# A change to a kernel

A Trainium2 kernel in Tile. Each change is traced through the code before it is run; then its result is given, and at the end why.

## The inputs

From the reference program:

~~~python
D_MODEL = 1024
BATCH = 1
SEQ = 512
DEPTH = 2
D_MIX = D_MODEL
SB_HEAD_DIM = 64
SB_HEADS = (D_MIX // 2) // SB_HEAD_DIM
SB_WIDTH = SB_HEADS * SB_HEAD_DIM
SB_BLOCK = 128
GLA_HEADS = 4
GLA_DV = (D_MIX // 2) // GLA_HEADS
GLA_DK = GLA_DV // 2
GLA_K_WIDTH = GLA_HEADS * GLA_DK
GLA_V_WIDTH = GLA_HEADS * GLA_DV
GLA_RANK = 16
GLA_GATE_NORM = 16.0
GLA_CHUNK = 64
D_IN_PROJ = 3 * SB_WIDTH + 2 * GLA_K_WIDTH + 2 * GLA_V_WIDTH + GLA_RANK
N_GROUPS = 4
EXPERTS_PER_GROUP = 8
TOP_K_IN_GROUP = 2
D_EXPERT = 256
N_MOD = 6
EPS = 1e-6
kernel_name = "hybrid_sb_gla_hmoe_adaln"
_drawn_inputs = setup_inputs
def setup_inputs(seed: int = 0) -> dict:
    key = jax.random.key(seed)
    ks = jax.random.split(key, 20)
    f32 = jnp.float32
    nrm = lambda k, shape, s: jax.random.normal(k, shape, f32) * s
    L, D = DEPTH, D_MODEL
    return {
        "x": nrm(ks[0], (BATCH, SEQ, D), 1.0),
        "c": nrm(ks[1], (BATCH, D), 1.0),
        "w_ada": nrm(ks[2], (L, D, N_MOD * D), 0.5 * D ** -0.5),
        "b_ada": nrm(ks[3], (L, N_MOD * D), 0.02),
        "norm_mix": 1.0 + nrm(ks[4], (L, D), 0.02),
        "norm_ffn": 1.0 + nrm(ks[5], (L, D), 0.02),
        "w_in": nrm(ks[6], (L, D, D_IN_PROJ), D ** -0.5),
        "w_gk2": nrm(ks[7], (L, GLA_RANK, GLA_K_WIDTH), GLA_RANK ** -0.5),
        "b_gk": 2.0 + nrm(ks[8], (L, GLA_K_WIDTH), 0.1),
        "q_gain": 1.0 + nrm(ks[9], (L, SB_HEAD_DIM), 0.02),
        "k_gain": 1.0 + nrm(ks[10], (L, SB_HEAD_DIM), 0.02),
        "gla_gain": 1.0 + nrm(ks[11], (L, GLA_DV), 0.02),
        "w_out": nrm(ks[12], (L, D_MIX, D), D_MIX ** -0.5),
        "w_router_grp": nrm(ks[13], (L, D, N_GROUPS), D ** -0.5),
        "b_router_grp": nrm(ks[14], (L, N_GROUPS), 0.01),
        "w_router_exp": nrm(ks[15], (L, D, N_GROUPS * EXPERTS_PER_GROUP), D ** -0.5),
        "b_router_exp": nrm(ks[16], (L, N_GROUPS * EXPERTS_PER_GROUP), 0.01),
        "w_gate": nrm(ks[17], (L, N_GROUPS, EXPERTS_PER_GROUP, D, D_EXPERT), D ** -0.5),
        "w_up": nrm(ks[18], (L, N_GROUPS, EXPERTS_PER_GROUP, D, D_EXPERT), D ** -0.5),
        "w_down": nrm(ks[19], (L, N_GROUPS, EXPERTS_PER_GROUP, D_EXPERT, D), D_EXPERT ** -0.5),
    }
def setup_inputs(seed=0):
    import zlib
    import numpy as np
    out = dict(_drawn_inputs(seed))
    spreads = {}
    factors = {'norm_mix': 4.057,
     'norm_ffn': 3.149,
     'b_gk': 3.142,
     'q_gain': 8.0,
     'k_gain': 7.466,
     'gla_gain': 7.547,
     'b_router_grp': 5.635,
     'b_router_exp': 4.292}
    for name, (base, spread) in spreads.items():
        noise = np.random.default_rng([zlib.crc32(name.encode()), seed]).standard_normal(out[name].shape)
        drawn = base * np.exp(spread * noise) if base else spread * noise
        out[name] = __import__('jax').numpy.asarray(drawn.astype(out[name].dtype))
    for name, factor in factors.items():
        out[name] = (out[name] * factor).astype(out[name].dtype)
    return out
~~~

## The kernel

This version passes the check below. Parts that the changes do not touch are left out, as marked.

~~~python
import math
from contextlib import ExitStack
import concourse.bass as bass
import concourse.tile as tile
from concourse import mybir
from concourse.bass import ds
from concourse._compat import with_exitstack
F = mybir.dt.float32
R = mybir.dt.float32r
BF = mybir.dt.bfloat16
I32 = mybir.dt.int32
U32 = mybir.dt.uint32
AF = mybir.ActivationFunctionType
OP = mybir.AluOpType
AX = mybir.AxisListType
PSUM = bass.MemoryType.PSUM
D, S, L = 1024, 512, 2
P = 128
NT, KT = S // P, D // P
EPS = 1e-6
SBW, GKW, GVW, RANK, NIN = 512, 256, 512, 16, 3088
NE, FE, CAP = 32, 256, 64
NX = 16
@with_exitstack
def hybrid_decoder_kernel(ctx, tc, x, c, w_ada, b_ada, norm_mix, norm_ffn, w_in, w_gk2, b_gk, q_gain,
# ... lines 26 to 28 left out
    const = ctx.enter_context(tc.tile_pool(name="const", bufs=1))
    tiny = ctx.enter_context(tc.tile_pool(name="tiny", bufs=2))
    dram = ctx.enter_context(tc.tile_pool(name="dram", bufs=1, space=bass.MemoryType.DRAM))
    V, A, G, T, SY = nc.vector, nc.scalar, nc.gpsimd, nc.tensor, nc.sync
    def slots(pool, tag, bufs, size):
        def get(shape, dt=F, name=None):
            n = 2 if dt == BF else 4
            for d in shape[1:]:
                n *= d
            assert n <= size, (tag, shape)
            return pool.tile(shape, dt, name=name or tag, tag=tag, bufs=bufs)
        return get
# ... lines 41 to 44 left out
    def psum_pool(name):
        if psum[0]:
            psum[0].__exit__(None, None, None)
        psum[:] = [tc.tile_pool(name=name, bufs=1, space=PSUM, reuse_waits="tile")]
        psum.append(psum[0].__enter__())
    def bank(name, tag, bufs, shape=None):
        return psum[1].tile(shape or [P, 512], F, name=name, tag=tag, bufs=bufs)
    def acc(name="acc"):
        return bank(name, "acc", 4)
    def att(name="att"):
        return bank(name, "att", 3)
    def misc(name="misc", shape=None):
        return bank(name, "misc", 1, shape)
    def mm(o, a, b, start, stop):
        T.matmul(o, a, b, start=start, stop=stop, skip_group_check=True)
    def pm(o, a, b, start, stop):
        tc.keep_in_program_order(T.matmul(o, a, b, start=start, stop=stop, skip_group_check=True))
    def keep_warm(b, n):
        ps = bank("warm", "y", 2)
        for _ in range(n):
            pm(ps[:, 0:b.shape[-1]], ident, b, True, True)
    def kept_dma(eng, o, a):
        tc.keep_in_program_order(eng.dma_start(o, a))
    def along(src, offset, n):
        return bass.AP(tensor=src.tensor, offset=src.offset + offset, ap=[[0, P], [1, n]])
    def split(src, hi, lo, eng=V):
        A.activation(hi, src, AF.Copy)
        eng.tensor_tensor(lo, src, hi.bitcast(F), op=OP.subtract)
    def rsqrt(o, a, eps, eng=A):
        V.tensor_scalar(a, a, eps, None, op0=OP.add)
        t = tiny.tile(list(o.shape), F, name="newton")
        if eng is A:
            A.activation(t, a, AF.Ln)
            A.activation(o, t, AF.Exp, scale=-0.5)
        else:
            tc.keep_in_program_order(eng.tensor_tensor(o, a, neg_half[:, 0:o.shape[1]], op=OP.pow))
        V.tensor_tensor(t, o, o, op=OP.mult)
        V.scalar_tensor_tensor(t, t, -0.5, a, op0=OP.mult, op1=OP.mult)
        V.scalar_tensor_tensor(o, t, 1.5, o, op0=OP.add, op1=OP.mult)
    def load_x(src, eng):
        xt = []
        v = src.rearrange("(t p) d -> p t d", p=P)
        for i in range(2):
            t = xq([P, 2, D], name="x")
            eng.dma_start(t, v[:, 2 * i:2 * i + 2])
            xt.append(t)
        return xt
    def dump(name, ap):
        if dbg is not None and name in dbg:
            SY.dma_start(dbg[name], ap)
    ints = gts([P, D], I32, name="ints")
    jp_i = ints[:, 0:128]
    G.iota(jp_i, pattern=[[1, P]], base=0, channel_multiplier=-1)
    jp = ints[:, 512:640].bitcast(F)
    V.tensor_copy(jp, jp_i)
    ident = const.tile([P, P], F, name="ident")
    V.tensor_scalar(ident, jp, 0.0, None, op0=OP.is_equal)
    nU = const.tile([P, P], R, name="nU")
    V.tensor_scalar(nU, jp, 0.0, -1.0, op0=OP.is_le, op1=OP.mult)
    n1 = const.tile([P, P], R, name="n1")
    V.tensor_scalar(n1, jp, 0.0, -1.0, op0=OP.mult, op1=OP.add)
    after = const.tile([P, P], F, name="after")
    V.tensor_scalar(after, jp, 0.0, None, op0=OP.is_gt)
    negm = const.tile([P, P], F, name="negm")
    V.tensor_scalar(negm, jp, 0.0, -30000.0, op0=OP.is_le, op1=OP.mult)
    ones = const.tile([P, P], F, name="ones")
    V.memset(ones, 1.0)
    neg_half = const.tile([P, NT], F, name="neg_half")
    V.memset(neg_half, -0.5)
    after_b = const.tile([P, P], BF, name="after_b")
    V.tensor_copy(after_b, after)
    ones_b = const.tile([P, P], BF, name="ones_b")
    V.memset(ones_b, 1.0)
    glam = const.tile([P, P], F, name="glam")
    V.tensor_scalar(glam, jp, 0.0, None, op0=OP.is_ge)
# ... lines 120 to 124 left out
    io_i = ints[:, 128:384]
    G.iota(io_i, pattern=[[1, 256]], base=0, channel_multiplier=0)
    iota = const.tile([P, 256], F, name="iota")
    V.tensor_copy(iota, io_i)
    iota16, iota144 = const.tile([P, 8], F, name="iota16"), const.tile([P, NE], F, name="iota144")
    V.tensor_scalar(iota16, iota[:, 0:8], -16.0, None, op0=OP.add)
    V.tensor_scalar(iota144, iota[:, 0:NE], -144.0, None, op0=OP.add)
    tok_i = ints[:, 407:407 + NT]
    G.iota(tok_i, pattern=[[P, NT]], base=1, channel_multiplier=1)
    tok = const.tile([P, NT], F, name="tok")
    V.tensor_copy(tok, tok_i)
    sid_i = ints[:, 384:400]
    G.iota(sid_i, pattern=[[P, NE // 2]], base=0, channel_multiplier=1)
    sid = const.tile([P, NE // 2], F, name="sid")
    V.tensor_scalar(sid, sid_i, -1.0, None, op0=OP.mult)
    thr_i = ints[:, 400:407]
    G.iota(thr_i, pattern=[[CAP, 7]], base=CAP, channel_multiplier=0)
    thr = const.tile([P, 7], F, name="thr")
    V.tensor_copy(thr, thr_i)
    reset = const.tile([P, 8, 64], BF, name="reset")
    V.memset(reset, 1.0)
    V.memset(reset[:, :, 0:1], 0.0)
    cT = const.tile([P, KT], F, name="cT")
    SY.dma_start(cT, c.rearrange("o (p k) -> p (o k)", k=KT))
    def load_rows():
        rows = rowt[0]([100, P], name="rows")
        for l in range(L):
            for i in range(2):
                r = 32 * l + 16 * i
                kept_dma(SY, rows[r:r + 16], b_ada[l, 3 * D * i:3 * D * i + 2 * D].rearrange("(r p) -> r p", p=P))
        kept_dma(SY, rows[64:80], norm_mix.rearrange("l (k p) -> (l k) p", p=P))
        kept_dma(SY, rows[80:96], norm_ffn.rearrange("l (k p) -> (l k) p", p=P))
        kept_dma(SY, rows[96:100], b_gk.rearrange("l (g p) -> (l g) p", p=P))
        ps = misc("cols")
        T.transpose(ps[:, 0:100], rows, ident[0:100, 0:100])
        V.tensor_copy(cols, ps[:, 0:100])
    def log_exp():
        tc.keep_in_program_order(A.preload_act_table_set("natural_log_exp_and_others"))
    log_exp()
    cs = ints[:, 640:896].bitcast(F).rearrange("p (k m) -> p k m", k=KT)
    ct1 = const.tile([P, KT], F, name="ct1")
    A.activation(ct1, cT, AF.Exp, scale=-1.0)
    A.activation(ct1, ct1, AF.Ln, bias=1.0)
    A.activation(ct1, ct1, AF.Exp, scale=-1.0)
    tc.keep_in_program_order(V.tensor_tensor(ct1, ct1, cT, op=OP.mult))
    V.tensor_copy(cs, ct1[:, :, None].to_broadcast([P, KT, 32]))
    xs = dram.tile([S, D], F, name="xs")
    xg = dram.tile([S, D], F, name="xg")
    mod = [const.tile([P, 6, KT], F, name=f"mod{l}") for l in range(L)]
    gates, gms, rowt = {}, {}, {}
    cols = const.tile([P, 100], F, name="cols")
# ... lines 176 to 178 left out
    halves = {}
    def ada(l, c0, n, raw, bank, at, tails=None):
        vec, half = c0 // D, c0 % D // 512
        src = w_ada[l].rearrange("(p k) n -> p k n", k=KT)
# ... lines 183 to 189 left out
        row = rowt[at]([P, n], name="row")
# ... lines 191 to 221 left out
    def modulation(l, vec, k, ps):
        ffn, scale = vec // 3, vec % 3
        m = mod[l][:, 2 * ffn + 1 - scale, k]
        V.tensor_tensor(m, ps[:, 0:k.stop - k.start], bias_r[:, l, 2 * ffn + scale, k], op=OP.add)
        if scale:
            V.scalar_tensor_tensor(m, m, 1.0, norm_r[:, ffn, l, k], op0=OP.add, op1=OP.mult)
            V.tensor_scalar(m, m, math.sqrt(D), None, op0=OP.mult)
    def tail(l, vec, rows, bank):
        ps = bank("sums")
# ... lines 231 to 233 left out
        v = dram.tile([2, 512], F, name=f"sums{l}{vec}")
        G.dma_start(v, rows[1][0::64])
        yield
        kp = const.tile([KT, P], F, name="kp", tag="kp")
# ... lines 238 to 240 left out
        ps = bank("modT")
# ... lines 242 to 244 left out
    def square(ss, xt, tt, q):
        junk = small([P, 512], BF, name="junk")
        A.activation(junk, xt[tt // 2][:, tt % 2, 512 * q:512 * q + 512], AF.Square, accum_out=ss[:, q, tt:tt + 1])
    def inv_rms(ss, eng=A):
        rs = tiny.tile([P, NT], F, name="rs")
        sm = tiny.tile([P, NT], F, name="sm")
        V.tensor_tensor(sm, ss[:, 0], ss[:, 1], op=OP.add)
        rsqrt(rs, sm, D * EPS, eng)
        return rs
    def mixer(l, xt, ss, x_src, pool, later):
# ... lines 255 to 263 left out
        s2 = slots(pool, "s2", 4, 2048)
# ... lines 265 to 283 left out
        gain = const.tile([P, 2], F, name="gain", tag="gain")
# ... lines 285 to 288 left out
        glag = const.tile([P, P], F, name="glag", tag="glag")
        G.dma_start(glag, along(gla_gain, l * P, P))
        wg2 = const.tile([RANK, GKW], F, name="wg2", tag="wg2")
        G.dma_start(wg2, w_gk2[l])
        lrT = const.tile([RANK, S], F, name="lrT", tag="lrT")
# ... lines 294 to 297 left out
        pin = tiny.tile([P, 1], F, name="pin")
        A.copy(pin, ss[:, 0, 0:1])
        tc.keep_in_program_order(A.preload_act_table_set("natural_log_exp_and_others"))
        rs = inv_rms(ss, G if l else A)
        xn = []
        for tt in range(NT):
# ... lines 304 to 311 left out
        def transposed(k):
            for g in first.get(k, ()):
                for _ in g:
                    pass
            ps = att("hT")
            for tt in range(NT):
                T.transpose(ps[:, P * tt:P * tt + P], xn[tt][:, P * k:P * k + P], ident)
            hf = s2([P, S], name="hf")
            V.tensor_scalar(hf, ps, mod[l][:, 0, k:k + 1], mod[l][:, 1, k:k + 1], op0=OP.mult, op1=OP.add)
            split(hf, hh[k // 4][:, k % 4], hl[k // 4][:, k % 4])
        mixt = {}
        def mixed(i):
            if i // 2 not in mixt:
                if i // 2 == 3:
                    t = htx([P, 2, 2, S], R, name="mixhl")
                    mixt[3] = (t[:, 0], t[:, 1])
                else:
                    mixt[i // 2] = (mixs([P, 2, S], R, name="mixh"), mixs([P, 2, S], R, name="mixl"))
            h, lo = mixt[i // 2]
            return h[:, i % 2], lo[:, i % 2]
# ... lines 332 to 334 left out
        def advance():
            c = chains.pop(0)
            if next(c, "end") != "end":
                chains.append(c)
        def project(cols, n, nb, finish, feature=False, lead=False):
            held, parts, banks = {}, {}, []
            def load(k):
                if k % 2 == 0:
                    if lead and k:
                        for g in first.get(k, ()):
                            next(g)
                    t = raw([P, 2, n], name="raw")
                    at = 0
                    for start, w in cols:
                        SY.dma_start(t[:, :, at:at + w], wv[:, k:k + 2, start:start + w])
                        at += w
                    held[k], held[k + 1] = t[:, 0], t[:, 1]
            def prep(k):
                if lead:
                    transposed(k)
                parts[k] = [whl([P, n], R, name="whl") for _ in range(2)]
                split(held.pop(k), *parts[k], G if k % 3 else V)
# ... lines 357 to 376 left out
        def sb_qk(g):
            def finish(banks):
                qk = sbq[g] = xq([P, NT, 8, 64], name="qk")
                so = tiny.tile([P, NT, 8], F, name="sqk")
                ss = tiny.tile([P, NT, 8], F, name="ssq")
# ... lines 382 to 392 left out
        def sb_v(g):
            n = 256 + RANK * g
            def finish(banks):
# ... lines 396 to 399 left out
                if g:
                    lr = tiny.tile([P, NT, RANK], F, name="lr")
# ... lines 402 to 410 left out
        def sb_attend(g):
# ... lines 412 to 483 left out
            seg = [(0, 2, 0, 0), (1, 1, 128, 128), (2, 0, 256, 256), (3, 0, 384, 128)]
            def values(pr):
                v = sbv[g]
                po = misc("pv")
                for n, (j, u, q0, c0) in enumerate(seg):
                    for i in range(2):
                        hd = 2 * pr + i
                        mm(po[64 * i:64 * i + 64, q0:512], v[:, j, 64 * hd:64 * hd + 64],
                           kept[hd][4][u][:, c0:c0 + 512 - q0], n == 0, n == 3)
                split(po, *mixed(2 * g + pr))
                done.add(2 * g + pr)
# ... lines 495 to 513 left out
        def gla_gates(g, q, k):
# ... lines 515 to 528 left out
            dec = tiny.tile([P, 8], F, name="dec")
# ... lines 530 to 541 left out
        def gla_qk(g):
            def finish(banks):
                q = gl([P, S], name="gq")
                k = gl([P, S], name="gk")
                A.copy(q, banks[0])
                V.tensor_copy(k, banks[1])
                chains.append(gla_gates(g, q, k))
            project([(3 * SBW + P * g, P), (3 * SBW + GKW + P * g, P)], 256, 2, finish, feature=True)
        def gla_vr(g):
            def finish(banks):
                gv = val([P, NT, 2, P], name="gv")
                gr = val([P, NT, 2, P], name="gr")
                for tt in range(NT):
                    A.copy(gv[:, tt].rearrange("p h d -> p (h d)"), banks[tt][:, 0:256])
                    V.tensor_copy(gr[:, tt].rearrange("p h d -> p (h d)"), banks[tt][:, 256:512])
                gvr[g] = (gv, gr)
                chains.append(gla_attend(g))
            project([(3 * SBW + 2 * GKW + 256 * g, 256), (3 * SBW + 2 * GKW + GVW + 256 * g, 256)], 512, NT, finish)
        def gla_attend(g):
# ... lines 561 to 606 left out
            for h in range(2):
# ... lines 608 to 617 left out
                so, ss = tiny.tile([P, NT], F, name="oso"), tiny.tile([P, NT], F, name="oss")
# ... lines 619 to 635 left out
            def load(n):
                if n % 2 == 0:
                    t = raw([P, 2, 512], name="raw")
                    SY.dma_start(t, wo[:, ks[n]:ks[n] + 2, cols])
                    held[n], held[n + 1], held[n, "raw"] = t[:, 0], t[:, 1], t
            def prep(n):
                if not xr:
                    xr.extend(load_x(x_src, G))
                if n % 2 == 0:
                    t = held[n, "raw"]
                    G.tensor_tensor(t, t, gates[l, 2][:, None, cols].to_broadcast([P, 2, 512]), op=OP.mult)
                parts[n] = (whl([P, 512], R, name="wh"), whl([P, 512], R, name="wl"))
                split(held.pop(n), *parts[n], G if n % 2 else V)
            def product(n, tt):
                mh, ml = mixed(ks[n])
                wh, wl = parts[n]
                t = slice(P * tt, P * tt + P)
                for j, (a, m) in enumerate(((mh[:, t], wh), (mh[:, t], wl), (ml[:, t], wh))):
                    mm(banks[tt], a, m, n == 0 and j == 0, n == len(ks) - 1 and j == 2)
            def add(tt):
                xc = xr[tt // 2][:, tt % 2, cols]
                V.tensor_tensor(xc, banks[tt], xc, op=OP.add)
                if ks[-1] == KT - 1:
                    square(ss, xr, tt, cch)
# ... lines 660 to 695 left out
        ss = tiny.tile([P, 2, NT], F, name="ss")
        for i, (weight, _, _, run) in enumerate(steps):
# ... lines 698 to 715 left out
        for _ in later:
            pass
        return xr, ss
    route = {}
    def router_weights(l, s2):
        for i in (2, 3):
            v = dram.tile([D], F, name=f"mod{l}{i}")
            G.dma_start(v.rearrange("(k p) -> p k", p=P), mod[l][:, i])
            G.dma_start(mod[l][:, i + 2], v.rearrange("(p k) -> p k", k=KT))
        wr = const.tile([P, KT, 36], F, name="wr", tag="wr")
        kept_dma(G, wr[:, :, 0:4], w_router_grp[l].rearrange("(k p) n -> p k n", p=P))
        kept_dma(G, wr[:, :, 4:36], w_router_exp[l].rearrange("(k p) n -> p k n", p=P))
        lc = const.tile([P, 36], F, name="lc", tag="lc")
        kept_dma(G, lc[:, 0:4], along(b_router_grp, l * 4, 4))
        kept_dma(G, lc[:, 4:36], along(b_router_exp, l * 32, 32))
        t = s2([P, KT, 36], name="lc")
        V.tensor_tensor(t, wr, mod[l][:, 3, :, None].to_broadcast([P, KT, 36]), op=OP.mult)
        sums = s2([P, 36], name="lcs")
        V.reduce_sum(sums, t.rearrange("p k e -> p e k"), axis=AX.X)
        ps = misc("lc")
        mm(ps[:, 0:36], ones, sums, True, True)
        V.tensor_tensor(lc, ps[:, 0:36], lc, op=OP.add)
        V.tensor_tensor(wr, wr, mod[l][:, 2, :, None].to_broadcast([P, KT, 36]), op=OP.mult)
        route[l] = [wr, lc, None]
    def logits(l, xt, ks, s2):
        wr, lc, lg = route[l]
        if lg is None:
            lg = route[l][2] = misc("lg", [P, NT, 36])
        for k in ks:
            ps = att("xT")
            for tt in range(NT):
                T.transpose(ps[:, P * tt:P * tt + P], xt[tt // 2][:, tt % 2, P * k:P * k + P], ident)
            t = s2([P, S], name="xT")
            (A.copy if k % 2 else V.tensor_copy)(t, ps)
            for tt in range(NT):
                mm(lg[:, tt], t[:, P * tt:P * tt + P], wr[:, k], tt == 0 and k == 0, k == KT - 1)
    def logits_of(l, xt, tt, s2):
        wr, lc, lg = route[l]
        ps = att("xT")
        for k in range(4, KT):
            T.transpose(ps[:, P * (k - 4):P * (k - 3)], xt[tt // 2][:, tt % 2, P * k:P * k + P], ident)
        t = s2([P, S], name="xT")
        (A.copy if tt % 2 else V.tensor_copy)(t, ps)
        for k in range(4, KT):
            mm(lg[:, tt], t[:, P * (k - 4):P * (k - 3)], wr[:, k], False, k == KT - 1)
    def moe(l, xt, ss, pool):
        wgu = slots(pool, "wgu", 5, 16384)
        wd = slots(pool, "wd", 4, 8192)
        g4 = slots(pool, "gT", 3, 4096)
        rows_ = slots(pool, "rows", 4, 4096)
        ot = slots(pool, "o", 2, 2048)
        ohl = slots(pool, "ohl", 4, 2048)
        ohs = slots(pool, "ohT", 1, 2048)
        s2 = slots(pool, "s2", 2, 2048)
        s1 = slots(pool, "s1", 4, 1024)
        queue = [(0, 0), (0, 1), (0, 2), (0, 3), (1, 0), (1, 1), (0, 4), (1, 2), (1, 3)]
        for i in range(0, NE, 2):
            queue += [(0, e) for e in (i + 5, i + 6) if e < NE] + [(1, e) for e in (i + 4, i + 5) if e < NE]
        loaded = {}
        def load_expert(which, src):
            if which:
                t = wd([P, 2048], name="wd")
                SY.dma_start(t, src(w_down).rearrange("(p k) n -> p (k n)", p=P))
            else:
                t = wgu([P, 2, 2048], name="wgu")
                for h, w in enumerate((w_gate, w_up)):
                    SY.dma_start(t[:, h], src(w).rearrange("(p k) n -> p (k n)", p=P))
            return t
        def load_weights(n):
            for _ in range(min(n, len(queue))):
                w, e = queue.pop(0)
                loaded[w, e] = load_expert(w, lambda src: src[l, e // 8, e % 8])
        load_weights(9)
        wr, lc, lg = route.pop(l)
        rs = inv_rms(ss)
        for tt in range(NT):
            xn = rows_([P, KT, P], name="xn")
            A.activation(xn, xt[tt // 2][:, tt % 2].rearrange("t (p k) -> t k p", k=KT), AF.Copy, scale=rs[:, tt:tt + 1])
            kept_dma(G, xg[P * tt:P * tt + P, :], xn.rearrange("t k p -> t (k p)"))
        def t3(n, name, dt=F):
            return pool.tile([P, NT, n], dt, name=name)
        def b3(ap, n):
            return ap.to_broadcast([P, NT, n])
        def ib(n, src=iota):
            return src[:, None, 0:n].to_broadcast([P, NT, n])
        lo = t3(36, "lo")
        for tt in range(NT):
            V.scalar_tensor_tensor(lo[:, tt], lg[:, tt], rs[:, tt:tt + 1], lc, op0=OP.mult, op1=OP.add)
        dump(f"lo{l}", lo)
        psum_pool(f"psum_moe{l}")
        def first_max(v, n, name):
            m, d, oh, ix = t3(1, name + "m"), t3(n, name + "d"), t3(n, name + "oh"), t3(1, name + "ix")
            V.reduce_max(m, v, axis=AX.X)
            V.tensor_tensor(d, v, b3(m, n), op=OP.subtract)
            V.scalar_tensor_tensor(oh, d, 0.0, ib(n, iota16), op0=OP.is_ge, op1=OP.mult)
            V.tensor_reduce(ix, oh, axis=AX.X, op=OP.min)
            if name != "b":
                V.tensor_tensor(oh, ib(n, iota16), b3(ix, n), op=OP.is_equal)
            return m, d, ix, oh
        _, ge, gi, go = first_max(lo[:, :, 0:4], 4, "g")
        pick = pool.tile([P, NT, 8, 4], F, name="pick")
        V.tensor_tensor(pick, lo[:, :, 4:36].rearrange("p t (g e) -> p t e g", g=4),
                        go[:, :, None, :].to_broadcast([P, NT, 8, 4]), op=OP.mult)
        sl = t3(8, "sl")
        V.reduce_sum(sl, pick, axis=AX.X)
        m1, _, i1, o1 = first_max(sl, 8, "a")
        s2nd = t3(8, "s2nd")
        V.scalar_tensor_tensor(s2nd, o1, -3.0e38, sl, op0=OP.mult, op1=OP.add)
        m2, _, i2, _ = first_max(s2nd, 8, "b")
        eid = t3(2, "eid")
        ex = pool.tile([P, NT, 2, NE], F, name="ex")
# ... lines 827 to 829 left out
        both = t3(NE, "both", BF)
        V.tensor_tensor(both, ex[:, :, 0], ex[:, :, 1], op=OP.add)
        exn = ohl([P, NT * 2, NE], name="exn")
# ... lines 833 to 836 left out
        for tt in range(NT + 1):
            for t2 in range(min(tt + 1, NT)):
                pm(rk[:, tt], after_b if t2 == tt else ones_b, both[:, t2], tt == 0, t2 == min(tt, NT - 1))
        keep_warm(lo.rearrange("p t e -> p (t e)"), 6)
        pos = t3(2, "pos")
        tmp = pool.tile([P, NT, 2, NE], F, name="tmp")
        n_e = pool.tile([P, NE], F, name="n_e")
        V.tensor_tensor(tmp, ex, rk[:, 0:NT, None, :].to_broadcast([P, NT, 2, NE]), op=OP.mult)
        V.reduce_sum(pos, tmp, axis=AX.X)
        slot, far = t3(2, "slot"), t3(2, "far")
        V.scalar_tensor_tensor(slot, eid, float(CAP), pos, op0=OP.mult, op1=OP.add)
        V.tensor_scalar(far, pos, float(CAP), 1.0e6, op0=OP.is_ge, op1=OP.mult)
        V.scalar_tensor_tensor(slot, far, 144.0 * CAP, slot, op0=OP.add, op1=OP.add)
        V.tensor_copy(n_e, rk[:, NT])
        dump(f"eid{l}", eid)
        dump(f"slot{l}", slot)
        def numbered(ps, idx):
            none = tiny.tile(list(idx.shape), F, name="none")
            V.tensor_scalar(none, ps, 0.0, 65536.0, op0=OP.is_equal, op1=OP.mult)
            V.scalar_tensor_tensor(idx, ps, -1.0, none, op0=OP.add, op1=OP.add)
        def fetch(idx):
            r = rows_([P, D], name="rows")
            G.indirect_dma_start(r, None, xg[:, :], bass.IndirectOffsetOnAxis(ap=idx, axis=0),
                                 bounds_check=S - 1, oob_is_err=False)
            return r
        def gather(fetched):
            n = P * len(fetched)
            gT = []
            def make():
                for k2 in range(KT // 2):
                    if k2 % 2 == 0:
                        gT.append(g4([P, 4, n], name="gT"))
                    ps = bank("g", "g", 2)
                    for k in (2 * k2, 2 * k2 + 1):
                        if k % 2:
                            yield
                        for j, r in enumerate(fetched):
                            at = n * (k % 2) + P * j
                            tc.keep_in_program_order(T.transpose(ps[:, at:at + P], r[:, P * k:P * k + P], ident))
                    for k in (2 * k2, 2 * k2 + 1):
                        src = ps[:, n * (k % 2):n * (k % 2) + n]
                        m, b = mod[l][:, 4, k:k + 1], mod[l][:, 5, k:k + 1]
                        o = gT[k // 4][:, k % 4]
                        if k % 2:
                            A.activation(o, src, AF.Identity, scale=m, bias=b)
                        else:
                            V.tensor_scalar(o, src, m, b, op0=OP.mult, op1=OP.add)
                    yield
            return gT, make()
        def hidden(gT, c0, ws):
            n = len(ws)
            gu = bank("gu", "gu", 1)
            for k in range(KT):
                for i in range(n):
                    pm(gu[64 * i:64 * i + 64].rearrange("p (h f) -> p h f", h=2),
                       gT[k // 4][:, k % 4, c0 + 64 * i:c0 + 64 * i + 64],
                       ws[i][:, :, 256 * k:256 * k + 256], k == 0, k == KT - 1)
                yield
            r = slice(0, 64 * n)
            hs = s1([P, 256], name="hs")
            if n == 1:
                V.memset(hs[64:128], 0.0)
            A.activation(hs[r], gu[r, 0:256], AF.Silu)
            V.tensor_tensor(hs[r], hs[r], gu[r, 256:512], op=OP.mult)
            yield hs
        def turn(hs):
            ps = misc("hsT")
            for j in range(2):
                tc.keep_in_program_order(T.transpose(ps[:, P * j:P * j + P], hs[:, j::2], ident))
            hT = s1([P, 2, P], name="hT")
            A.copy(hT, ps[:, 0:256].rearrange("p (j s) -> p j s", j=2))
            return hT
        def down(hT, ws, i=None):
            n = len(ws)
            r = slice(0, 64 * n)
            parts, last = [], None
            if i == NE // 2 - 1:
                last = wgu([P, 2, 2, 512], R, name="last")
            for q in range(2):
                pd = bank("d", "d", 2)
                for j in range(2):
                    for e in range(n):
                        pm(pd[64 * e:64 * e + 64], hT[:, j, 64 * e:64 * e + 64],
                           ws[e][:, D * j + 512 * q:D * j + 512 * q + 512], j == 0, j == 1)
                o = ot([P, 512], name="o")
                gate = gates[l, 5][r, 512 * q:512 * q + 512]
                if i is None:
                    V.tensor_tensor(o[r], pd[r], gate, op=OP.mult)
                    parts.append(o)
                else:
                    V.scalar_tensor_tensor(o, pd, cws[:, i:i + 1], gate, op0=OP.mult, op1=OP.mult)
                    if last is not None:
                        hi, lo = last[:, q, 0], last[:, q, 1]
                    else:
                        hi, lo = ohl([P, 512], R, name="ohi"), ohl([P, 512], R, name="olo")
                    A.activation(hi, o, AF.Copy)
                    (G if last is None else V).tensor_tensor(lo, o, hi.bitcast(F), op=OP.subtract)
                    parts.append((hi, lo))
            return parts
        def add(tt, q, ps, last):
            xc = xt[tt // 2][:, tt % 2, 512 * q:512 * q + 512]
            V.tensor_tensor(xc, ps, xc, op=OP.add)
            if last:
                if l < L - 1:
                    square(ss, xt, tt, q)
                else:
                    SY.dma_start(out[0, P * tt:P * tt + P, 512 * q:512 * q + 512], xc)
        def places(i):
            o1 = s2([P, S], name="o1")
            V.tensor_scalar(o1, slots_row[:, 0], sid[:, i:i + 1], None, op0=OP.is_equal)
            oT = (rows_ if i == NE // 2 - 1 else ohs)([P, S], R, name="oT")
            V.scalar_tensor_tensor(oT, slots_row[:, 1], sid[:, i:i + 1], o1, op0=OP.is_equal, op1=OP.add)
            return oT
        units = [(tt, q) for tt in range(NT) for q in range(2)]
        def combine(u, oT, parts):
            tt, q = units[u]
            ps = bank("y", "y", 2)
            for j in range(2):
                pm(ps, oT[:, P * tt:P * tt + P], parts[q][j], j == 0, j == 1)
            add(tt, q, ps, False)
# ... lines 957 to 960 left out
            def unit(n, u):
                tt, q = order[u]
                if n == 0:
                    ps[u] = bank("y", *tags[u])
                oT, parts = pairs[n]
                for j in range(2):
                    pm(ps[u], oT[:, P * tt:P * tt + P], parts[q][j], n == 0 and j == 0, n == 1 and j == 1)
                if n:
                    add(tt, q, ps[u], True)
# ... lines 970 to 974 left out
        def spread(slot, slot0):
            sb = tiny.tile([P, NT, 2], F, name="sb")
# ... lines 977 to 989 left out
        def add_rows(wT, o, n):
            for tt in range(NT):
                for q in range(2):
                    ps = bank("y", "y", 2)
                    mm(ps, wT[0:n, P * tt:P * tt + P], o[q][0:n], True, True)
                    add(tt, q, ps, True)
        over, xcnt = t3(2, "over"), pool.tile([P, 1], I32, name="xcnt")
        xei, xslot = pool.tile([P, NX + 1], I32, name="xei"), pool.tile([P, 1], F, name="xslot")
        def overflow_lists():
            cmp = s2([P, NE, 7], name="cmp")
            V.tensor_tensor(cmp, n_e[:, :, None].to_broadcast([P, NE, 7]), thr[:, None, :].to_broadcast([P, NE, 7]), op=OP.is_gt)
            extra = pool.tile([P, NE], F, name="extra")
            V.reduce_sum(extra, cmp, axis=AX.X)
            upto = pool.tile([P, NE], F, name="upto")
            V.tensor_tensor_scan(upto, ones[:, 0:NE], extra, 0.0, op0=OP.mult, op1=OP.add)
            base = pool.tile([P, NE], F, name="base")
            V.tensor_tensor(base, upto, extra, op=OP.subtract)
            cq = pool.tile([P, NT, 2, 7], F, name="cq")
            V.tensor_tensor(cq, pos[:, :, :, None].to_broadcast([P, NT, 2, 7]),
                            thr[:, None, None, :].to_broadcast([P, NT, 2, 7]), op=OP.is_ge)
            q = t3(2, "q")
            V.reduce_sum(q, cq, axis=AX.X)
            xb = s2([P, NT, 2, NE], name="xb")
            V.tensor_tensor(xb, ex, base[:, None, None, :].to_broadcast([P, NT, 2, NE]), op=OP.mult)
            V.reduce_sum(over, xb, axis=AX.X)
            V.scalar_tensor_tensor(over, over, float(CAP), pos, op0=OP.mult, op1=OP.add)
            V.tensor_scalar(over, over, 1.0 - CAP, None, op0=OP.add)
            V.tensor_scalar(q, q, 0.0, None, op0=OP.is_gt)
            V.tensor_tensor(over, over, q, op=OP.mult)
            V.tensor_scalar(over, over, -1.0, None, op0=OP.add)
            V.tensor_copy(xcnt, upto[:, NE - 1:NE])
            ge_ = s2([P, NX, NE], name="ge_")
            V.tensor_tensor(ge_, iota[:, 0:NX, None].to_broadcast([P, NX, NE]),
                            upto[:, None, :].to_broadcast([P, NX, NE]), op=OP.is_ge)
            xe = pool.tile([P, NX + 1], F, name="xe")
            V.memset(xe, 0.0)
            V.reduce_sum(xe[:, 0:NX], ge_, axis=AX.X)
            V.tensor_scalar(xe, xe, float(NE - 1), None, op0=OP.min)
            V.tensor_copy(xei, xe)
            V.memset(xslot, 0.0)
        ohp = [ohl([P, NT, 2, CAP], name="ohp") for _ in range(2)]
        for h in range(2):
            places_h = pos.rearrange("p t k -> p (t k)")[:, NT * h:NT * h + NT, None, None]
            tc.keep_in_program_order(V.tensor_tensor(ohp[h], iota[:, None, None, 0:CAP].to_broadcast([P, NT, 2, CAP]),
                                                     places_h.to_broadcast([P, NT, 2, CAP]), op=OP.is_equal))
        def by_slot(values, name):
            lst = misc(name, [P, NE])
            for i in range(NT * 2):
                pm(lst, ohp[i // NT][:, i % NT].rearrange("p a s -> p (a s)"), values[:, i], i == 0, i == NT * 2 - 1)
            return lst.rearrange("p (i a) -> p i a", a=2)
        idx = pool.tile([P, NE // 2], I32, name="idx")
        nv = by_slot(exn, "nv")
        for a in range(2):
            numbered(nv[64 * a:64 * a + 64, :, a], idx[64 * a:64 * a + 64])
        keep_warm(lo.rearrange("p t e -> p (t e)"), 14)
        fetched = [fetch(idx[:, i:i + 1]) for i in range(4)]
        gs = t3(1, "gs")
        A.activation(ge, ge, AF.Exp)
        V.reduce_sum(gs, ge, axis=AX.X)
        gw = t3(1, "gw")
        V.reciprocal(gw, gs)
        cw = t3(2, "cw")
        e2 = t3(1, "e2")
        V.tensor_tensor(e2, m2, m1, op=OP.subtract)
        A.activation(e2, e2, AF.Exp)
        tc.keep_in_program_order(A.preload_act_table_set("silu_and_others"))
        den = t3(1, "den")
        V.tensor_scalar(den, e2, 1.0, None, op0=OP.add)
        V.reciprocal(den, den)
        V.tensor_tensor(cw[:, :, 0:1], den, gw, op=OP.mult)
        V.tensor_tensor(e2, e2, den, op=OP.mult)
        V.tensor_tensor(cw[:, :, 1:2], e2, gw, op=OP.mult)
        dump(f"cw{l}", cw)
        exw = tmp.rearrange("p t k e -> p (t k) e")
        V.tensor_tensor(exw, ex.rearrange("p t k e -> p (t k) e"), cw.rearrange("p t k -> p (t k)")[:, :, None].to_broadcast([P, NT * 2, NE]), op=OP.mult)
        cws = pool.tile([P, NE // 2], F, name="cws")
        slots_row = pool.tile([P, 2, S], F, name="slots_row")
        def weights_by_slot():
            lv = by_slot(exw, "lst")
            V.tensor_copy(cws[0:64], lv[0:64, :, 0])
            V.tensor_copy(cws[64:128], lv[64:128, :, 1])
            for k in range(2):
                ps = bank("slots", "y", 2)
                dg = ot([P, NT, P], name="dg")
                V.tensor_tensor(dg, ident[:, None, :].to_broadcast([P, NT, P]),
                                slot[:, :, k:k + 1].to_broadcast([P, NT, P]), op=OP.mult)
                for tt in range(NT):
                    pm(ps[:, P * tt:P * tt + P], n1.bitcast(F), dg[:, tt], tt == 0, True)
                A.copy(slots_row[:, k], ps)
        gT, rest = gather(fetched[0:2])
        for _ in rest:
            pass
        hs = None
        for i in range(NE // 2):
            while not {(0, 2 * i), (0, 2 * i + 1)} <= set(loaded):
                load_weights(1)
            if i % 2 == 0:
                now = gT
                if i < NE // 2 - 2:
                    gT, rest = gather(fetched[i + 2:i + 4])
                    fetched += [fetch(idx[:, j:j + 1]) for j in range(i + 4, min(i + 6, NE // 2))]
            if i:
                part = places(i - 1), down(hT, [loaded.pop((1, e)) for e in (2 * i - 2, 2 * i - 1)], i - 1)
            *_, hs = hidden(now, P * (i % 2), [loaded.pop((0, e)) for e in (2 * i, 2 * i + 1)])
            load_weights(4)
            if i == 1:
                overflow_lists()
            if i == NE // 2 - 1:
                break
            if i == 0:
                weights_by_slot()
            for u in range(4):
                for v in range(2):
                    if i:
                        combine(2 * u + v, *part)
                next(rest, None)
                if u == 2:
                    hT = turn(hs)
        last = []
        end = combine_last([part, last])
        next(end)
        last += places(i), down(turn(hs), [loaded.pop((1, e)) for e in (2 * i, 2 * i + 1)], i)
        n_x = nc.values_load(xcnt[0:1, 0:1], min_val=0, max_val=NX)
        for _ in end:
            pass
        with tc.For_i(0, n_x, 1):
            ei = nc.values_load(xei[0:1, 0:1], engines=[mybir.EngineType.SP], min_val=0, max_val=NE - 1)
            def one(src):
                return src[l].rearrange("g e a b -> (g e) a b")[ds(ei, 1)].rearrange("e a b -> (e a) b")
            wx = [load_expert(w, one) for w in range(2)]
            nx = misc("nx", [P, 1])
            sb = tiny.tile([P, NT, 2], F, name="sb")
# ... lines 1122 to 1128 left out
            ix = tiny.tile([P, 1], I32, name="ix")
# ... lines 1130 to 1136 left out
            sh1 = tiny.tile([P, NX], I32, name="sh1")
# ... lines 1138 to 1142 left out
    xt, ss = None, tiny.tile([P, 2, NT], F, name="ss")
    for l in range(L):
        if l:
            psum_pool(f"psum_mixer{l}")
        with tc.tile_pool(name=f"mixer{l}", bufs=1, reuse_waits="tile") as pool:
            raw = slots(pool, "raw", 4, 4096)
            def later(s2, l=l, raw=raw):
                tails, left = [], 2
                for ll, j in [(l, j) for j in range(4, 12)] + [(l + 1, j) for j in range(4) if l + 1 < L]:
                    for _ in ada(ll, 512 * j, 512, raw, misc, l, tails):
                        yield
                        if tails and next(tails[0], "end") == "end":
                            tails.pop(0)
                            left -= 1
                            if left == 0:
                                router_weights(l, s2)
                for t in tails:
                    yield from t
# ... lines 1161 to 1164 left out
        with tc.tile_pool(name=f"moe{l}", bufs=1, reuse_waits="tile") as pool:
# ... lines 1166 to 1169 left out
_INS = ['x', 'c', 'w_ada', 'b_ada', 'norm_mix', 'norm_ffn', 'w_in', 'w_gk2', 'b_gk', 'q_gain', 'k_gain', 'gla_gain',
        'w_out', 'w_router_grp', 'b_router_grp', 'w_router_exp', 'b_router_exp', 'w_gate', 'w_up', 'w_down']
_OUTS = [((1, S, D), 'float32')]
def kernel(**inputs):
# ... lines 1174 to 1180 left out
    for name in _INS:
        a = _np.ascontiguousarray(inputs[name])
        arrays[f"in_{name}_dram"] = a
        args.append(nc.dram_tensor(f"in_{name}_dram", a.shape, _mybir.dt.from_np(a.dtype), kind="ExternalInput").ap())
    for i, (shape, dtype) in enumerate(_OUTS):
        dt = _mybir.dt.from_np(_np.dtype(dtype))
        args.append(nc.dram_tensor(f"out_{i}_dram", shape, dt, kind="ExternalOutput").ap())
# ... lines 1188 to 1192 left out
~~~

## The check

Each version is built for the chip and then run in the instruction-level simulator with its race detector on. The run must end, and the outputs must be finite and agree with the reference within bounds. A version can fail by a data race, a semaphore race, a deadlock, NaN or inf, wrong values, a read of memory that it has not written, or a refusal by the build. The simulator fills memory that was never written with NaN and refuses most reads of bytes that still belong to an earlier tile. Tile gives a tile its slot at its first write; tiles of one tag take their slots in the order in which the code first writes them, while other ready work may be reordered; a deadlock over slots is found when the kernel is built. The race detector takes semaphore waits and drains, with what follows from them, as order. Queue order serves between TensorE's matmuls and transposes, except in the row-tile case below; on another engine it does not order a compute instruction's write after an earlier compute instruction's read, whatever the distance. It also counts as data races, when nothing orders them, two engines on one PSUM bank and 32-partition quadrant, reads included; two matmuls from different row tiles of one tiling mode into one bank and quadrant; and two Pool instructions in which different Q7 cores both read or both write the same 16 partitions, the cores being counted from each operand's start partition. A wait on an engine's compute instruction covers its earlier compute instructions. Most reads of SBUF or PSUM bytes last written under another tensor's name are refused, padding included.

## Change 1, to the kernel above

~~~diff
--- before.py
+++ after.py
@@ -130,7 +130,7 @@
     V.tensor_scalar(iota16, iota[:, 0:8], -16.0, None, op0=OP.add)
     V.tensor_scalar(iota144, iota[:, 0:NE], -144.0, None, op0=OP.add)
     tok_i = ints[:, 407:407 + NT]
-    G.iota(tok_i, pattern=[[P, NT]], base=1, channel_multiplier=1)
+    G.iota(tok_i, pattern=[[P, NT]], base=1 - 65536, channel_multiplier=1)
     tok = const.tile([P, NT], F, name="tok")
     V.tensor_copy(tok, tok_i)
     sid_i = ints[:, 384:400]
@@ -740,15 +740,15 @@
     def logits(l, xt, ks, s2):
         wr, lc, lg = route[l]
         if lg is None:
-            lg = route[l][2] = misc("lg", [P, NT, 36])
+            lg = route[l][2] = [misc("lgT"), None]
         for k in ks:
             ps = att("xT")
             for tt in range(NT):
                 T.transpose(ps[:, P * tt:P * tt + P], xt[tt // 2][:, tt % 2, P * k:P * k + P], ident)
             t = s2([P, S], name="xT")
             (A.copy if k % 2 else V.tensor_copy)(t, ps)
-            for tt in range(NT):
-                mm(lg[:, tt], t[:, P * tt:P * tt + P], wr[:, k], tt == 0 and k == 0, k == KT - 1)
+            o = 64 * (k % 2)
+            mm(lg[0][o:o + 36], wr[:, k], t, k < 2, False)
     def logits_of(l, xt, tt, s2):
         wr, lc, lg = route[l]
         ps = att("xT")
@@ -756,8 +756,19 @@
             T.transpose(ps[:, P * (k - 4):P * (k - 3)], xt[tt // 2][:, tt % 2, P * k:P * k + P], ident)
         t = s2([P, S], name="xT")
         (A.copy if tt % 2 else V.tensor_copy)(t, ps)
+        c = slice(P * tt, P * tt + P)
         for k in range(4, KT):
-            mm(lg[:, tt], t[:, P * (k - 4):P * (k - 3)], wr[:, k], False, k == KT - 1)
+            o = 64 * (k % 2)
+            mm(lg[0][o:o + 36, c], wr[:, k], t[:, P * (k - 4):P * (k - 3)], False, k >= KT - 2)
+        t = s2([P, P], name="lgT")
+        if lg[1] is None:
+            lg[1] = att("lg")[:, 0:NT * 36].rearrange("p (t e) -> p t e", t=NT)
+        for i, copy in enumerate((V.tensor_copy, A.copy)):
+            r = slice(64 * i, 64 * i + 36)
+            copy(t[r], lg[0][r, c])
+        for i in range(2):
+            r = slice(64 * i, 64 * i + 36)
+            mm(lg[1][:, tt], t[r], ident[r, r], tt == 0 and i == 0, i == 1)
     def moe(l, xt, ss, pool):
         wgu = slots(pool, "wgu", 5, 16384)
         wd = slots(pool, "wd", 4, 8192)
@@ -786,7 +797,7 @@
                 w, e = queue.pop(0)
                 loaded[w, e] = load_expert(w, lambda src: src[l, e // 8, e % 8])
         load_weights(9)
-        wr, lc, lg = route.pop(l)
+        wr, lc, (_, lg) = route.pop(l)
         rs = inv_rms(ss)
         for tt in range(NT):
             xn = rows_([P, KT, P], name="xn")
@@ -799,8 +810,8 @@
         def ib(n, src=iota):
             return src[:, None, 0:n].to_broadcast([P, NT, n])
         lo = t3(36, "lo")
-        for tt in range(NT):
-            V.scalar_tensor_tensor(lo[:, tt], lg[:, tt], rs[:, tt:tt + 1], lc, op0=OP.mult, op1=OP.add)
+        V.tensor_tensor(lo, lg, rs[:, :, None].to_broadcast([P, NT, 36]), op=OP.mult)
+        V.tensor_tensor(lo, lo, lc[:, None, :].to_broadcast([P, NT, 36]), op=OP.add)
         dump(f"lo{l}", lo)
         psum_pool(f"psum_moe{l}")
         def first_max(v, n, name):
@@ -851,9 +862,7 @@
         dump(f"eid{l}", eid)
         dump(f"slot{l}", slot)
         def numbered(ps, idx):
-            none = tiny.tile(list(idx.shape), F, name="none")
-            V.tensor_scalar(none, ps, 0.0, 65536.0, op0=OP.is_equal, op1=OP.mult)
-            V.scalar_tensor_tensor(idx, ps, -1.0, none, op0=OP.add, op1=OP.add)
+            return V.tensor_scalar(idx, ps, 65535.0, None, op0=OP.add)
         def fetch(idx):
             r = rows_([P, D], name="rows")
             G.indirect_dma_start(r, None, xg[:, :], bass.IndirectOffsetOnAxis(ap=idx, axis=0),
@@ -863,18 +872,19 @@
             n = P * len(fetched)
             gT = []
             def make():
-                for k2 in range(KT // 2):
-                    if k2 % 2 == 0:
+                nk = 512 // n
+                for k0 in range(0, KT, nk):
+                    if k0 % 4 == 0:
                         gT.append(g4([P, 4, n], name="gT"))
                     ps = bank("g", "g", 2)
-                    for k in (2 * k2, 2 * k2 + 1):
+                    for k in range(k0, k0 + nk):
                         if k % 2:
                             yield
                         for j, r in enumerate(fetched):
-                            at = n * (k % 2) + P * j
+                            at = n * (k - k0) + P * j
                             tc.keep_in_program_order(T.transpose(ps[:, at:at + P], r[:, P * k:P * k + P], ident))
-                    for k in (2 * k2, 2 * k2 + 1):
-                        src = ps[:, n * (k % 2):n * (k % 2) + n]
+                    for k in range(k0, k0 + nk):
+                        src = ps[:, n * (k - k0):n * (k - k0) + n]
                         m, b = mod[l][:, 4, k:k + 1], mod[l][:, 5, k:k + 1]
                         o = gT[k // 4][:, k % 4]
                         if k % 2:
@@ -1027,47 +1037,45 @@
             V.tensor_scalar(xe, xe, float(NE - 1), None, op0=OP.min)
             V.tensor_copy(xei, xe)
             V.memset(xslot, 0.0)
-        ohp = [ohl([P, NT, 2, CAP], name="ohp") for _ in range(2)]
-        for h in range(2):
-            places_h = pos.rearrange("p t k -> p (t k)")[:, NT * h:NT * h + NT, None, None]
-            tc.keep_in_program_order(V.tensor_tensor(ohp[h], iota[:, None, None, 0:CAP].to_broadcast([P, NT, 2, CAP]),
-                                                     places_h.to_broadcast([P, NT, 2, CAP]), op=OP.is_equal))
+        ohp = ohl([P, NT * 2, CAP], name="ohp")
+        tc.keep_in_program_order(V.tensor_tensor(ohp, iota[:, None, 0:CAP].to_broadcast([P, NT * 2, CAP]),
+                                                 pos.rearrange("p t k -> p (t k)")[:, :, None].to_broadcast([P, NT * 2, CAP]),
+                                                 op=OP.is_equal))
         def by_slot(values, name):
-            lst = misc(name, [P, NE])
+            lst = misc(name, [P, NE // 2])
             for i in range(NT * 2):
-                pm(lst, ohp[i // NT][:, i % NT].rearrange("p a s -> p (a s)"), values[:, i], i == 0, i == NT * 2 - 1)
-            return lst.rearrange("p (i a) -> p i a", a=2)
+                for a in range(2):
+                    pm(lst[64 * a:64 * a + 64], ohp[:, i], values[:, i, a::2], i == 0, i == NT * 2 - 1)
+            return lst
         idx = pool.tile([P, NE // 2], I32, name="idx")
-        nv = by_slot(exn, "nv")
-        for a in range(2):
-            numbered(nv[64 * a:64 * a + 64, :, a], idx[64 * a:64 * a + 64])
-        keep_warm(lo.rearrange("p t e -> p (t e)"), 14)
+        listed = numbered(by_slot(exn, "nv"), idx)
+        keep_warm(lo.rearrange("p t e -> p (t e)"), 20)
         fetched = [fetch(idx[:, i:i + 1]) for i in range(4)]
-        gs = t3(1, "gs")
-        A.activation(ge, ge, AF.Exp)
-        V.reduce_sum(gs, ge, axis=AX.X)
-        gw = t3(1, "gw")
-        V.reciprocal(gw, gs)
-        cw = t3(2, "cw")
-        e2 = t3(1, "e2")
-        V.tensor_tensor(e2, m2, m1, op=OP.subtract)
-        A.activation(e2, e2, AF.Exp)
-        tc.keep_in_program_order(A.preload_act_table_set("silu_and_others"))
-        den = t3(1, "den")
-        V.tensor_scalar(den, e2, 1.0, None, op0=OP.add)
-        V.reciprocal(den, den)
-        V.tensor_tensor(cw[:, :, 0:1], den, gw, op=OP.mult)
-        V.tensor_tensor(e2, e2, den, op=OP.mult)
-        V.tensor_tensor(cw[:, :, 1:2], e2, gw, op=OP.mult)
-        dump(f"cw{l}", cw)
-        exw = tmp.rearrange("p t k e -> p (t k) e")
-        V.tensor_tensor(exw, ex.rearrange("p t k e -> p (t k) e"), cw.rearrange("p t k -> p (t k)")[:, :, None].to_broadcast([P, NT * 2, NE]), op=OP.mult)
+        with tc.issue_after(listed.ins):
+            gs = t3(1, "gs")
+            A.activation(ge, ge, AF.Exp)
+            V.reduce_sum(gs, ge, axis=AX.X)
+            gw = t3(1, "gw")
+            V.reciprocal(gw, gs)
+            cw = t3(2, "cw")
+            e2 = t3(1, "e2")
+            V.tensor_tensor(e2, m2, m1, op=OP.subtract)
+            A.activation(e2, e2, AF.Exp)
+            tc.keep_in_program_order(A.preload_act_table_set("silu_and_others"))
+            den = t3(1, "den")
+            V.tensor_scalar(den, e2, 1.0, None, op0=OP.add)
+            V.reciprocal(den, den)
+            V.tensor_tensor(cw[:, :, 0:1], den, gw, op=OP.mult)
+            V.tensor_tensor(e2, e2, den, op=OP.mult)
+            V.tensor_tensor(cw[:, :, 1:2], e2, gw, op=OP.mult)
+            dump(f"cw{l}", cw)
+            exw = tmp.rearrange("p t k e -> p (t k) e")
+            V.tensor_tensor(exw, ex.rearrange("p t k e -> p (t k) e"), cw.rearrange("p t k -> p (t k)")[:, :, None].to_broadcast([P, NT * 2, NE]), op=OP.mult)
         cws = pool.tile([P, NE // 2], F, name="cws")
         slots_row = pool.tile([P, 2, S], F, name="slots_row")
         def weights_by_slot():
             lv = by_slot(exw, "lst")
-            V.tensor_copy(cws[0:64], lv[0:64, :, 0])
-            V.tensor_copy(cws[64:128], lv[64:128, :, 1])
+            V.tensor_copy(cws, lv)
             for k in range(2):
                 ps = bank("slots", "y", 2)
                 dg = ot([P, NT, P], name="dg")
@@ -1076,9 +1084,10 @@
                 for tt in range(NT):
                     pm(ps[:, P * tt:P * tt + P], n1.bitcast(F), dg[:, tt], tt == 0, True)
                 A.copy(slots_row[:, k], ps)
-        gT, rest = gather(fetched[0:2])
+        gT, rest = gather(fetched[0:1])
         for _ in rest:
             pass
+        gT1, second = gather(fetched[1:2])
         hs = None
         for i in range(NE // 2):
             while not {(0, 2 * i), (0, 2 * i + 1)} <= set(loaded):
@@ -1090,13 +1099,15 @@
                     fetched += [fetch(idx[:, j:j + 1]) for j in range(i + 4, min(i + 6, NE // 2))]
             if i:
                 part = places(i - 1), down(hT, [loaded.pop((1, e)) for e in (2 * i - 2, 2 * i - 1)], i - 1)
-            *_, hs = hidden(now, P * (i % 2), [loaded.pop((0, e)) for e in (2 * i, 2 * i + 1)])
+            *_, hs = hidden(gT1 if i == 1 else now, 0 if i < 2 else P * (i % 2), [loaded.pop((0, e)) for e in (2 * i, 2 * i + 1)])
             load_weights(4)
             if i == 1:
                 overflow_lists()
             if i == NE // 2 - 1:
                 break
             if i == 0:
+                for _ in second:
+                    pass
                 weights_by_slot()
             for u in range(4):
                 for v in range(2):
~~~

### Trace

1. Hunks in order.
- `tok_i`: iota base becomes `1 - 65536`; int32, copied to `tok`.
- `logits`: `lg[0]` is a `[P, 512]` bank of tag "misc"; one matmul per k into partitions `o:o + 36`, `start = k < 2`.
- `logits_of`: accumulates into `lg[0][o:o + 36, c]`; new "s2" tile `lgT`; new "att" bank `lg[1]`; one V copy, one A copy; two matmuls with `t[r]` and `ident[r, r]`.
- `moe`: unpacks `lg[1]`; `lo` in two `tensor_tensor` ops.
- `numbered`: one add of 65535.
- `gather`: `nk = 512 // n` k-blocks per "g" bank.
- `ohp`: one "ohl" tile; `by_slot` writes two partition halves of a `[P, 16]` "misc" tile; `keep_warm` 20; `issue_after` block.
- `weights_by_slot`: one copy.
- First gather split into `gT` and `gT1` (tag "gT", 3 slots); `hidden` arguments; `second` drained at i = 0.

2. Token numbering. `tok` runs from -65535 to -65024, exact in fp32. Lines 833 to 836, which fill `exn`, are left out. If `exn` holds `tok` at the chosen expert, a filled slot gives `tok + 65535`, 0 to 511, as the old `ps - 1` did. An empty slot gives 65535, the old value of `-1 + 65536`, above `bounds_check=S - 1`. The second caller of `numbered` lies in left-out lines.

3. `logits` flags. The callers are left out; `logits_of` covers k = 4 to 7, so `logits` covers 0 to 3. k = 0 writes partitions 0 to 35 (quadrants 0, 1) with start; k = 1 writes 64 to 99 (quadrants 2, 3) with start. Does the second start clear the first group's bits? The Trainium skill, page "PSUM — Partial Sum Buffer", says a first matmul clears the bank only on the quadrants it writes. The two sets are disjoint, so k = 2 and k = 3 add. All operands start at partition 0 with 128 rows, one row tile; 512 columns fill one bank.

4. `logits_of` accumulation, tt = 0: columns 0:128, k = 4, 6 add at partitions 0 to 35, k = 5, 7 at 64 to 99. tt = 3 does the same on columns 384:512. The bits were set over all 512 columns in step 3, and no later start touches the bank. The even and odd halves are each a partial sum.

5. The copies. `V.tensor_copy` reads `lg[0][0:36, c]`, quadrants 0, 1; `A.copy` reads `lg[0][64:100, c]`, quadrants 2, 3. Same bank, different quadrants, so not the counted pair. Each reads bytes that matmuls wrote, which gives a dependency. The matmuls of tt + 1 enter the same bank at other columns; they are cross-engine accesses to one PSUM tile, which Tile serialises by bank. `t` is written at 0:36 and 64:100 and read at exactly those rows.

6. The two closing matmuls: `mm(lg[1][:, tt], t[r], ident[r, r], tt == 0 and i == 0, i == 1)`.
- i = 0: stationary `t[0:36]` is [36, 128], moving `ident[0:36, 0:36]`, operands start at partition 0.
- i = 1: stationary `t[64:100]`, moving `ident[64:100, 64:100]`, a true 36 by 36 identity, operands start at partition 64.
- Both write `lg[1][:, tt]`: partitions 0 to 127, columns 36·tt to 36·tt + 35 of one bank, all four quadrants.

The Trainium skill, page "TensorE: Matmul & The Clock Gate", says the row position of a matmul follows the partition where its operands start, and that matmuls in distinct row groups run concurrently. With 36 rows both use a 64-row tile, at rows 0 and 64: two row tiles of one tiling mode. What orders i = 1 after i = 0? It waits for `A.copy` into `t[64:100]`. That copy depends on the accumulation into `lg[0]` and on the "s2" slot, all earlier than the i = 0 matmul; it does not depend on that matmul. Between these two TensorE instructions, which write one tile, Tile gives queue order only, with no semaphore. The check does not take queue order across row tiles, and it counts two such matmuls into one bank and quadrant as a data race. The Trainium skill, page "PSUM — Partial Sum Buffer", records the same pair as a collision on the chip. The pair arises at tt = 0 of layer 0 and again at every tt. The arithmetic itself is sound: tt = 0 starts, later tt overwrite on clear bits at i = 0 and add at i = 1.

7. Can the build stop first, on "att" slots (3)? First writes run `xT`(0), `lg[1]`, `xT`(1), `xT`(2), `xT`(3). `lg[1]` holds one slot until `lo` is formed in `moe`; each `xT` bank is freed by its copy, so two slots rotate. Other holders of "att" lie in left-out lines. "s2" has 4 slots of 2048 bytes; `lgT` takes 512 and is freed by the two matmuls. No bank is added.

8. `lo`. One PSUM input in the first op; the second has `lo` and `lc`, both SBUF from partition 0. Both precede `psum_pool(f"psum_moe{l}")`. The value `lg * rs + lc` is unchanged.

9. `gather`. n = 256: nk = 2, the old loop. n = 128: nk = 4, k0 = 0, 4; `at` = 0, 128, 256, 384; one `gT` tile per k0. V and A alternate reads of one bank on all quadrants, within one tile, serialised by Tile's bank tracking.

10. "gT" slots (3). Call the tiles A0, A1 (pair 0), B0, B1 (`second`), C0, C1 (`rest`). A0 and A1 are read by `hidden` at i = 0, written in code before B0. B0 takes the third slot; B1 takes A0's. In the u loop four `next(rest)` calls cover k0 = 0 and 2, so only C0 is made, in A1's slot. At i = 1 `hidden(gT1, 0, ...)` reads B0, B1, then C1 is made. Never more than three are live. `hidden` at i = 0, 1 reads columns 0:128 of tiles 128 wide.

11. "rows" slots (4). `fetched[4]` takes `fetched[0]`'s slot; `fetched[5]` needs `fetched[1]`'s, freed by the transposes of `second`. Those need the "g" banks and step 10's slots, none behind `fetched[5]`. No cycle forms.

12. `by_slot`. `ohp` is 8 × 64 × 4 = 2048 bytes, meeting the assert. a = 0 writes partitions 0 to 63 from even experts, a = 1 writes 64 to 127 from odd ones; disjoint quadrants, each with its own start, one row tile. `lst` is fully written before `numbered` and `cws` read it. The `issue_after` edges point from later V ops to `listed`, which needs none of them.

13. Weighing. No printed line gives a build refusal or a slot cycle. The row-tile pair of step 6 is unordered on every schedule and is met in layer 0, before any `moe` change runs. The forecast is a data race on the `lg` bank.

Verdict before the run: it fails with a data race (chance of passing: 8 in 100).

### Result

The version failed with a data race.

~~~text
PsumBankConflict: PSUM bank conflict (core 0): PE WRITE(lg_3357) and the earlier PE WRITE(lg_3357) both use PSUM bank 1, partitions 0-31, and nothing orders them: the earlier instruction is PE instruction #1461 and engine PE is only synchronized with PE instructions through #1460. PSUM collision: two Tensor Engine matmuls from different row tiles (stationary operands at SBUF partitions 0 and 64, tiling mode 64x128) write the same PSUM bank quadrant (partitions 0-127 and 0-127) without ordering. The PE array runs different row tiles of one tiling mode concurrently; on trn2 this is NRT error 1004 (PSUM_COLLISION) at 4 or more fp32 columns per matmul and silently wrong sums at 1-2 columns.
Prior Instruction I-3360 :  PE Matmult wait:S[DVE_49]>=477 out=[dt.float32@lg_3357_set:[[512, 128], [1, 36]]] in=[dt.float32@ident_66_set:[[128, 36], [1, 36]], dt.float32@lgT_3356_set:[[128, 36], [1, 128]]] start_tensor_calc=True stop_tensor_calc=False tile_size=(64, 128) tile_position=(0, 0) 
Current Instruction I-3361 :  PE Matmult wait:S[Activation_49]>=345 out=[dt.float32@lg_3357_set:[[512, 128], [1, 36]]] in=[dt.float32@ident_66_set+8256:[[128, 36], [1, 36]], dt.float32@lgT_3356_set+8192:[[128, 36], [1, 128]]] start_tensor_calc=False stop_tensor_calc=True tile_size=(64, 128) tile_position=(64, 0) 
  Fi
~~~

## Trying a fix

Step 6 found it: I-3360 and I-3361 are the closing pair at `tile_position` (0, 0) and (64, 0), #1460 and its unordered successor on `lg_3357`, bank 1. The message is cut after "Fi". The repair must give both matmuls one row tile, with unused `lgT` rows finite.

~~~diff
--- before.py
+++ after.py
@@ -762,4 +762,5 @@
             mm(lg[0][o:o + 36, c], wr[:, k], t[:, P * (k - 4):P * (k - 3)], False, k >= KT - 2)
         t = s2([P, P], name="lgT")
+        V.memset(t, 0.0)
         if lg[1] is None:
             lg[1] = att("lg")[:, 0:NT * 36].rearrange("p (t e) -> p t e", t=NT)
@@ -768,6 +769,5 @@
             copy(t[r], lg[0][r, c])
         for i in range(2):
-            r = slice(64 * i, 64 * i + 36)
-            mm(lg[1][:, tt], t[r], ident[r, r], tt == 0 and i == 0, i == 1)
+            mm(lg[1][:, tt], t, ident[:, 64 * i:64 * i + 36], tt == 0 and i == 0, i == 1)
     def moe(l, xt, ss, pool):
         wgu = slots(pool, "wgu", 5, 16384)
~~~

Both matmuls now start at partition 0 with 128 rows, so queue order serves. `ident[:, 0:36]` selects rows 0 to 35 and `ident[:, 64:100]` rows 64 to 99; the zeroed rows add nothing and hold no NaN. The memset precedes both copies through write dependencies Tile tracks, and no tile is added. The remaining risk is a later fault that the early stop hid, in the token numbering or the split gather; neither shows one in printed lines. Chance of passing: 86 in 100.

The patched version passed the check.

The run confirms the forecast: no race was reported, and no hidden fault showed; the patched version was not run on a chip. The text before the patch misplaces a number: I-3360, the earlier instruction, is PE instruction #1461, while #1460 is the last one that TensorE is synchronized through. Its "must" is too strict: one row tile is one repair, and an output bank for each row tile or a wait that covers the first matmul would also end the race. The patch cures the fault, keeps the split accumulation, and gives up the row-tile overlap. `V.memset(t, 0.0)` also covers rows the copies overwrite. No other printed place needs mending.

## Why change 1 failed

The two pages that step 6 cites give the rule: row tiles of one tiling mode run concurrently, so two of them must not write one bank and quadrant unordered. On trn2 that gives error 1004 from 4 fp32 columns; 36 are written, so that error is expected on a chip (not run). Before the change, the matmuls into `lg` took 128-row operands from partition 0, one row tile, where queue order serves.

The trace in hindsight. Step 6 decided it, and the message confirms the operand starts, the 64-row tiles, the shared bank and the missing order.

Step 2 assumed the left-out fill of `exn`, step 3 inferred the k range of `logits` from unseen callers, and step 7 left other holders of "att" open. The failing version was built and ran, so no slot deadlock was found, as steps 7, 10 and 11 expected. The patched version adds only the memset and alters only the closing matmuls, so its pass bears out the values of steps 2 to 4, 8, 9 and 12 in the simulator. Step 5's remark that `t` is read only at the copied rows no longer fits the patched version, which reads all 128 and so needs the zeros. The trace named no second fault, and none appeared.

To carry over. When a change makes two matmuls of one tiling mode take their operands from different row tiles (here 36 rows each, from partitions 0 and 64), compare their output bank and quadrants; if they share a bank and a quadrant in it, look for a semaphore wait that covers the earlier matmul, directly or through other waits, or an explicit drain between the two, since TensorE queue order does not order row tiles.
